# A change to a kernel

A Trainium2 kernel in raw Bass. Each change is traced through the code before it is run; then its result is given, and at the end why.

## The inputs

From the reference program:

~~~python
D_MODEL = 2048
BATCH = 1
SEQ = 256
DEPTH = 1
HEAD_DIM = 128
N_HEADS_TOTAL = D_MODEL // HEAD_DIM
N_HEADS_A = N_HEADS_TOTAL // 2
N_HEADS_B = N_HEADS_TOTAL - N_HEADS_A
DIFF_QK_DIM = HEAD_DIM // 2
WIDTH_A = N_HEADS_A * HEAD_DIM
WIDTH_B = N_HEADS_B * HEAD_DIM
MIX_WIDTH = WIDTH_A + WIDTH_B
IN_PROJ_WIDTH = 3 * WIDTH_A + 3 * WIDTH_B
DILATED_PATTERNS = ((128, 1), (512, 4), (2048, 16))
D_FF = -(-8 * D_MODEL // (3 * 256)) * 256
ROPE_THETA = 10000.0
RMS_EPS = 1e-6
Q_BLOCK = 128
CHUNK = 64
ROPE_THETA_2 = 500000.0
N_MEM = 256
EPS = 1e-6
MLA_HEADS = 8
MLA_NOPE = 128
MLA_ROPE = 64
MLA_V = 128
MLA_Q_LORA = 512
MLA_KV_LORA = 256
DSA_HEADS = 8
DSA_HEAD_DIM = 128
DSA_ROT = DSA_HEAD_DIM // 4
IDX_HEADS = 16
IDX_DIM = 64
IDX_ROT = IDX_DIM // 4
TOPK_MAX = 256
X_HEADS = 4
X_HEAD_DIM = 128
D_FF_2 = 4 * D_MODEL
MIX_WIDTH_2 = MLA_HEADS * MLA_V + DSA_HEADS * DSA_HEAD_DIM
D_IN = int(sum(IN_SPLITS))
_drawn_inputs = setup_inputs
def setup_inputs(seed=0):
    out = dict(first_inputs(seed))
    for name, value in second_inputs(seed + 1).items():
        if name != "x":
            out[name + "_2"] = value
    return out
def setup_inputs(seed=0):
    import zlib
    import numpy as np
    out = dict(_drawn_inputs(seed))
    spreads = {}
    factors = {'g_out_a': 2.715,
     'lambda_q1': 2.81,
     'lambda_k1': 8.0,
     'lambda_q2': 8.0,
     'g_subln_b': 3.432,
     'g_mix_2': 2.994,
     'g_cq_2': 8.0,
     'g_ckv_2': 8.0,
     'g_cross_2': 8.0,
     'g_mem_2': 8.0,
     'g_mlp_2': 9.739,
     'g_final_2': 7.868}
    for name, (base, spread) in spreads.items():
        noise = np.random.default_rng([zlib.crc32(name.encode()), seed]).standard_normal(out[name].shape)
        drawn = base * np.exp(spread * noise) if base else spread * noise
        out[name] = __import__('jax').numpy.asarray(drawn.astype(out[name].dtype))
    for name, factor in factors.items():
        out[name] = (out[name] * factor).astype(out[name].dtype)
    return out
~~~

## The kernel

This version passes the check below. Parts that the changes do not touch are left out, as marked.

~~~python
import numpy as np
import concourse.bass as bass
from concourse import mybir
F32 = mybir.dt.float32
F32R = mybir.dt.float32r
I32 = mybir.dt.int32
ALU = mybir.AluOpType
ACT = mybir.ActivationFunctionType
AX = mybir.AxisListType.X
P = 128
S = 256
MT = S // P
D = 2048
KD = D // P
DFF1, DFF2 = 5632, 8192
# ... lines 16 to 18 left out
TILE = 1024
# ... lines 20 to 25 left out
KB = 1024
# ... lines 27 to 56 left out
    def next(self, *name):
        self.n += self.step
        self.values[name] = self.n
        return self.sem, self.step
    def at(self, *name):
        return self.sem, self.values[name] if self.counted else 1
    def now(self):
        return self.sem, self.n
class Counting:
    def same(self, *a, **k):
        return self
    matmul = transpose = activation = tensor_tensor = tensor_scalar = scalar_tensor_tensor = tensor_reduce = same
    tensor_copy = reciprocal = memset = max = match_replace = dma_start = wait_ge = then_inc = same
def build(nc, a, out):
    base0 = -(-nc.sbuf_base // 128) * 128
    plan = {}
    at_ = base0
    for name, size in (("raw", 32 * KB), ("whi", 16 * KB), ("wlo", 16 * KB), ("x", 16 * KB), ("h", 32 * KB),
                       ("big", 64 * KB), ("acc", 16 * KB), ("rope", 8 * KB), ("mem", 8 * KB), ("small", 7 * KB + 256)):
        plan[name] = (at_, size)
        at_ += size
    def sb(name, region, off, shape, dt=F32):
        start, size = plan[region]
        n = 4 * int(np.prod(shape))
        assert off + n <= size, (name, off, n, size)
        return nc.alloc_sbuf_tensor_at(name, [P] + list(shape), dt, offset=start + off)
    raw_all = sb("raw", "raw", 0, [RAW, TILE])
    raw = [raw_all[:, r, :] for r in range(RAW)]
    whi = [sb(f"whi{r}", "whi", 4 * KB * r, [TILE], F32R) for r in range(SPLIT)]
    wlo = [sb(f"wlo{r}", "wlo", 4 * KB * r, [TILE], F32R) for r in range(SPLIT)]
    x = sb("x_res", "x", 0, [MT, D])
    h_both = sb("h_both", "h", 0, [2, KD, S], F32R)
    h_hi, h_lo = h_both[:, 0, :, :], h_both[:, 1, :, :]
    acc = [sb(f"ada_acc{i}", "acc", 8 * KB * i, [D]) for i in range(2)]
    kxT = sb("cross_kT", "mem", 0, [4, S])
    vx = sb("cross_v", "mem", 4 * KB, [MT, 512])
    off = [0]
    def small(name, shape, dt=F32):
        t = sb(name, "small", off[0], shape, dt)
        off[0] += -(-4 * int(np.prod(shape)) // 32) * 32
        return t
    ident = small("ident", [P])
    causal = small("causal", [S])
    chunk = small("chunk", [S])
    cols = small("param_cols", [NCOL])
    mod = small("mod_cols", [96])
    gsc = small("gain_cols", [KD])
    trig = small("trig", [2, MT, NROT])
    one = small("one", [1])
    mhalf = small("minus_half", [16])
    sil = small("silu_c", [KD])
    sq = small("sum_of_squares", [32])
    sq2 = small("root_mean_square", [32])
    nm = [small(f"neg_max{i}", [8]) for i in range(2)]
    den = [small(f"denominator{i}", [8]) for i in range(2)]
    rden = [small(f"reciprocal{i}", [8]) for i in range(2)]
    lam = small("lam", [4])
    posf = small("pos_f", [2 * MT])
    posi = small("pos_i", [2 * MT], I32)
    wi = small("w_idx", [MT, 16])
    m8 = small("max8", [8])
    proj = sb("proj", "big", 0, [MT, IN1])
    dilated = sb("dilated", "big", 62 * KB, [S])
    norm_x = [sb(f"norm_x{m}", "big", 8 * KB * m, [D]) for m in range(MT)]
    norm_f = sb("norm_f", "big", 16 * KB, [8, S])
    x_T = sb("x_T", "h", 16 * KB, [KD, S])
    rope_a = [sb("rope_t", "rope", 0, [TILE])] + [sb(f"rope_u{i}", "rope", 4 * KB + 2 * KB * i, [512]) for i in range(2)]
    gate_row = sb("gate_row", "big", 50 * KB, [D])
    diag = {2: sb("diag2", "h", 8 * KB, [KD, P])}
    bias_row = sb("gate_bias", "rope", 0, [D])
    gain_row = sb("gate_gain_rows", "acc", 0, [D])
    ones_sq = sb("ones_sq", "big", 63 * KB, [P])
    hid1 = sb("hidden1_T", "big", 0, [DFF1 // P, S])
    hid2 = sb("hidden2_T", "big", 0, [DFF2 // P, S])
    sg1 = sb("silu_gate", "big", 58 * KB, [MT, BANK])
    up_lo = [sb(f"up_low_part{i}", "acc", 8 * KB * i, [4, S]) for i in range(2)]
    up_sum = [sb(f"up_sum{i}", "acc", 8 * KB * i + 4 * KB, [4, S]) for i in range(2)]
    row_root = sb("root_in_all_rows", "mem", 0, [S])
    root_diag = sb("root_diagonals", "mem", KB, [MT, P])
    ones_up = sb("ones_for_root", "mem", 2 * KB, [P])
# ... lines 137 to 143 stand in the diff
    y_part = [sb("y_first_half", "acc", 0, [MT, TILE]), sb("y_second_half", "h", 20 * KB, [MT, TILE])]
    vec1 = sb("vec_rows1", "h", 0 * KB, [P])
    vec2 = sb("vec_rows2", "h", 1 * KB, [P])
    inv = sb("inv_freq", "h", 2 * KB, [NROT])
    ang = sb("angles", "h", 3 * KB, [MT, NROT])
    rnd = sb("turns", "h", 5 * KB, [MT, NROT])
    angr = sb("reduced", "h", 7 * KB, [2, MT, NROT])
    lamv = sb("lambda_rows", "h", 10 * KB, [4, 64])
    sil_t = sb("silu_tmp", "h", 11 * KB, [KD])
    post_tmp = [sb(f"post_tmp{m}", "big", (24 + 8 * m) * KB, [D]) for m in range(MT)]
    half_junks = [sb(f"half_junk{m}", "h", (24 + 4 * m) * KB, [TILE]) for m in range(MT)]
    mixb_hi = sb("mix_b_hi", "big", 16 * KB, [8, S], F32R)
    mixb_lo = sb("mix_b_lo", "big", 40 * KB, [8, S], F32R)
    memt = sb("mem_rows", "h", 16 * KB, [MT, D])
    mem_hi = sb("mem_hi", "big", 24 * KB, [KD, S], F32R)
    mem_lo = sb("mem_lo", "big", 40 * KB, [KD, S], F32R)
    junk_m = sb("junk_m", "big", 16 * KB, [D])
    kx = sb("cross_k", "big", 56 * KB, [MT, 512])
    work1 = [sb(f"w1_{n}", "big", (48 + o) * KB, [w]) for n, o, w in (("qT", 0, TILE), ("kT", 4, TILE), ("s0", 8, 512), ("s1", 10, TILE))]
    pj = sb("proj_2", "big", 0, [MT, IN2])
    qiT = sb("q_idx_T", "big", 40 * KB, [8, P])
    rel = [sb("idx_relu0", "big", 44 * KB, [4, S]), sb("idx_relu1", "acc", 0, [4, S])]
    cq_hi = sb("cq_hi", "big", 48 * KB, [6, S], F32R)
    cq_lo = sb("cq_lo", "big", 54 * KB, [6, S], F32R)
    cq_junk = sb("cq_junk", "rope", 0, [512])
    score = sb("score", "acc", 4 * KB, [S])
    kept = sb("score_left", "acc", 5 * KB, [S])
    rope_c = [sb("rope_t2", "acc", 6 * KB, [256])] + [sb(f"rope_v{i}", "acc", 7 * KB + KB // 2 * i, [128]) for i in range(2)]
    krT = sb("k_rope_T", "acc", 10 * KB, [S])
    kiT = sb("k_idx_T", "acc", 12 * KB, [S])
    twin = sb("keys_twice", "acc", 13 * KB, [MT, 2, 64])
    selb = sb("selection", "acc", 14 * KB, [MT, S])
    mla_k0 = sb("mla_k0", "rope", 0, [MT, 512])
    mla_v0 = sb("mla_v0", "rope", 4 * KB, [MT, 512])
    KM = [mla_k0[:, :, :], pj[:, :, O_QD + 512:O_QD + 1024]]
    VM = [mla_v0[:, :, :], pj[:, :, O_KD + 512:O_KD + 1024]]
    QM = [pj[:, :, O_VD:O_VD + 512], pj[:, :, O_VD + 512:O_VD + 1024]]
    qr = sb("mla_q_rope", "big", 60 * KB, [MT, 8, 64])
    qrT = sb("q_rope_T", "acc", 8 * KB, [2, S])
    kept_o = sb("dsa_0_o_T", "big", 60 * KB, [4, S])
    work2 = [sb(f"w2_{n}", region, o * KB, [TILE]) for n, region, o in (("qT", "big", 40), ("kT", "big", 44), ("s0", "acc", 0), ("s1", "big", 48))]
    work3 = [sb(f"w3_{n}", "big", o * KB, [TILE]) for n, o in (("qT", 32), ("pT", 36), ("s0", 52), ("s1", 56))]
    mix0 = [sb("mix_0_hi", "rope", 0, [4, S], F32R), sb("mix_0_lo", "rope", 4 * KB, [4, S], F32R)]
    mix1 = [sb("mix_1_hi", "big", 52 * KB, [4, S], F32R), sb("mix_1_lo", "big", 56 * KB, [4, S], F32R)]
    qx = sb("cross_q", "big", 0, [MT, 512])
    ox_hi = sb("cross_o_hi", "big", 8 * KB, [4, S], F32R)
    ox_lo = sb("cross_o_lo", "big", 12 * KB, [4, S], F32R)
    g_row = sb("g_final_rows", "acc", 0, [D])
    ps = nc.alloc_psum_tensor("ps", [P, 8, BANK], F32)
    def r32(ap):
        return ap.bitcast(F32)
    weights = []
    def col_tiles(w, nk, c0, width=BANK):
        n0 = len(weights)
        for j in range(nk // 2):
            rows = w[2 * j * P:(2 * j + 2) * P, c0:c0 + width]
            weights.append((rows.rearrange("(k p) n -> p k n", p=P), width))
        return n0
    UNIT = {}
    class Sevens:
        def __init__(self, name, w, nk, pairs):
            self.name, self.n0, self.pairs, self.units = name, len(weights), pairs, []
            for half in range(2):
                for q in range(nk // 2):
                    for kt in (2 * q, 2 * q + 1):
                        weights.append((w[kt * P:(kt + 1) * P, half * TILE:(half + 1) * TILE], 0))
                    if q in pairs:
                        self.units += [(half, pairs.index(q), part) for part in range(4)]
                        weights.extend([(None, 0), (None, 0)])
                    else:
                        self.units += [(half, None, 2 * q), (half, None, 2 * q + 1)]
            self.half, self.all = [u[0] for u in self.units].index(1), len(self.units)
            self.at = {u: i for i, u in enumerate(self.units) if u[1] is not None}
            with_rows = [i for i, (_, s, part) in enumerate(self.units) if s is None or part in (0, 3)]
            self.slot = {i: k % 4 for k, i in enumerate(with_rows)}
            self.was = {i: with_rows[k - 4] for k, i in enumerate(with_rows) if k >= 4}
            for i, u in enumerate(self.units):
                UNIT[self.n0 + i] = (self, *u)
    def seven_tiles(name, w, nk, pairs):
        d = Sevens(name, w, nk, pairs)
        return d.n0, d
    def row_tiles(w, *orders):
        n0 = len(weights)
        for half, order in enumerate(orders):
            for kt in order:
                weights.append((w[kt * P:(kt + 1) * P, half * TILE:(half + 1) * TILE], 0))
        return n0
    N_KC = col_tiles(a["w_k_cross_2"][0], KD, 0)
    N_VC = col_tiles(a["w_v_cross_2"][0], KD, 0)
    WIN_C = [3072, 3584, 4096, 4608, 5120, 5632, 0, 1024, 2048, 512, 1536, 2560]
    N_IN = len(weights)
    for c in range(4):
        for col in WIN_C[:3]:
            col_tiles(a["w_in"][0][4 * c * P:(4 * c + 4) * P, :], 4, col)
    for col in WIN_C[3:]:
        col_tiles(a["w_in"][0], KD, col)
    MIX_ORDER = [*range(8, 16), *range(8)]
    N_WO = row_tiles(a["w_out"][0], MIX_ORDER, MIX_ORDER)
    N_GATE, N_UP1 = [], []
    for i in range(DFF1 // BANK):
# ... lines 244 to 251 stand in the diff
    SLOTS2 = []
    def slot_2(kind, i, w, nk, c0, width=BANK):
        SLOTS2.append((kind, i, len(weights), nk, width))
        col_tiles(w, nk, c0, width)
    def in2_slot(s):
        slot_2("in2", s, a["w_in_2"][0], KD, W2_C[s], CKR if s == 1 else BANK)
        if s == 1:
            for n in range(len(weights) - 8, len(weights)):
                j = n - len(weights) + 8
                w_also[n] = (a["w_in_2"][0][2 * j * P:(2 * j + 2) * P, O_KI:IN2].rearrange("(k p) n -> p k n", p=P), CKR)
                weights[n] = (weights[n][0], CKR + KIW)
    for s in range(5):
        in2_slot(s)
    for i in range(4):
        slot_2("kvb", i, a["w_kvb_2"][0], 2, BANK * i)
    for i in range(4):
        slot_2("qb", i, a["w_qb_2"][0], 4, 384 * i, 384)
    for s in range(5, 10):
        in2_slot(s)
    N_W2 = SLOTS2[0][2]
    MLA_HEAD = (0, 2, 1, 3)
    MIX2_ORDER = [*MLA_HEAD, *(4 + h for h in MLA_HEAD), *range(8, KD)]
    N_WO2 = row_tiles(a["w_out_2"][0], MIX2_ORDER, MIX2_ORDER)
    BEAT2 = N_W2 + 24
    slot2_at = {n0 - BEAT2: x for x, (_, _, n0, _, _) in enumerate(SLOTS2)}
    slot2_of = {n - BEAT2: x for x, (_, _, n0, nk, _) in enumerate(SLOTS2) for n in range(n0, n0 + nk // 2)}
    IN2_X = {i: x for x, (kind, i, _, _, _) in enumerate(SLOTS2) if kind == "in2"}
    QB_X = {i: x for x, (kind, i, _, _, _) in enumerate(SLOTS2) if kind == "qb"}
    QX_ORDER = [(0, 0), (0, 1), (1, 0), (0, 2), (0, 3), (1, 1), (1, 2), (1, 3)]
    N_QX = len(weights)
    for half, j in QX_ORDER:
# ... lines 283 to 289 stand in the diff
    ADA += [(part, kt, half) for part in range(2, 6) for kt in range(KD) for half in range(2)]
    PART_AT = {part: 32 * part for part in range(2, 6)}
    ACC_OF = (0, None, 1, 1, 0, 1)
    ada_at = {n: [] for n in range(N_END)}
    ADA_FIRST = [0, 1, 2, 3, 4, 5]
    for i in range(6, 64):
        ada_at[(i - 6) // 2].append(i)
    BUSY = (26, 27, 33, 34, 41, 52, 63, 66, 67, 74, 82, 85, 88, 89, 94, 96, 98, 99, 104, 105)
    TWICE = (101, 103, 107, 109, 111, 113, 117, 120)
    free = sorted([t for t in range(15, 123) if t not in BUSY] + list(TWICE))
    for i in range(96):
        ada_at[N_IN + free[i]].append(64 + i)
    for i in range(32):
        ada_at[N_GATE[0] + 2 * i + 8].append(160 + i)
    IN_LAST = (4, 12, 20, 28)
    STARTS = {"B0": 36, "B1": 47, "B2": 58, "B3": 69, "A0": 80, "A1": 91}
    BEFORE = {"B1": "B0", "B2": "B1", "B3": "B2", "A0": "B3", "A1": "A0"}
    V_SLOT = {"B0": 4, "B1": 4, "B2": 5, "B3": 5, "A0": 8, "A1": 11}
    MIX_AT = {"B0": (81, 2), "B1": (84, 2), "A0": (93, 0), "A1": (104, 4)}
    IDX_STARTS = (5, 16)
    STARTS2 = {"M0": 30, "M1": 41, "D0": 52, "D1": 64}
    BEFORE2 = {"M1": "M0", "D0": "M1", "D1": "D0"}
    MIX2_AT = {"M0": 39, "M1": 50, "D0": 68, "D1": 73}
    MIX2_KTS = {"M0": range(0, 4), "M1": range(4, 8), "D0": range(8, 12), "D1": range(12, 16)}
    H_IN, H_FFN, H_W2, H_QX, H_UP = range(5)
    FFN_BANKS = {0: (2, 3, 4, 5), 1: (6, 7, 2, 3), "both": (None,) * 4 + (4, 5, 6, 7)}
    def ffn_rows(m):
        return slice(0, S) if m == "both" else slice(m * P, (m + 1) * P)
    BANKS = {"attn": ((0, 2), (4, 6)), "ffn": ((0, 6), (2, 4)), "mix": ((0, 2), (4, 6)), "cross": ((0, 2), (4, 6)), "mlp": ((0, 4), (2, 6))}
    X_BANKS = {H_W2: [(0, 1), (6, 7), (2, 3), (4, 5)], H_QX: [(0, 1), (2, 3), (2, 3), (4, 5)], H_UP: [(0, 1), (2, 3), (2, 3), (6, 7)]}
    UP_BANKS = ((0, 1, 4, 5), (2, 3, 6, 7))
    X_SLOT = {"mix": 8, "cross": 12, "mlp": 8, "final": 12}
    LAST_SLOT = 16
    def last_piece(b):
        return x[:, 1, TILE + b * BANK:TILE + (b + 1) * BANK], ps[:, BANKS["mlp"][1][1] + b, :]
    fetches = []
    w_fetch, ada_fetch = {}, {}
    def fetch_weight(n):
        w_fetch[n] = len(fetches)
        fetches.append(("w", n))
    def fetch_ada(i):
        ada_fetch[i] = len(fetches)
        fetches.append(("ada", i))
    for i in ADA_FIRST[:4]:
        fetch_ada(i)
    fetch_weight(0)
    for i in ADA_FIRST[4:]:
        fetch_ada(i)
    fetch_weight(1)
    for n in range(N_END):
        if n + 2 < N_END and weights[n + 2][0] is not None:
            fetch_weight(n + 2)
        for i in ada_at[n]:
            fetch_ada(i)
    def pair_blocks(n):
        r = w_fetch[n] % RAW
        assert r % 2 == 0 and w_fetch[n + 1] % RAW == r + 1
        return raw_all[:, r:r + 2, :].rearrange("p r (b n) -> p (r b) n", b=2)
    def weight_source(n):
        d, half, s, part = UNIT.get(n, (None, 0, None, 0))
        if s is None:
            return raw[w_fetch[n] % RAW][:, 0:2 * weights[n][1] or TILE]
        if part > 1:
            return b_sums[d.name][:, 2 * part - 4:2 * part - 2, :]
        rb = pair_blocks(n - part)
        return (rb[:, 0:4:2, :], rb[:, 3, :])[part]
    def weight_part(ring, n):
        t = ring[n % SPLIT]
        if n in UNIT and UNIT[n][2] is not None:
            return t[:, 0:BANK] if UNIT[n][3] == 1 else t[:, :].rearrange("p (b n) -> p b n", b=2)
        return t[:, 0:2 * weights[n][1] or TILE]
    HIDDEN = {"ffn": hid1, "mlp": hid2}
    def row_source(d, i):
        _, s, part = d.units[i]
        hid = HIDDEN[d.name]
        if s is None:
            return hid[:, part, :], slice(0, S)
        kt = 2 * d.pairs[s]
        return (hid[:, kt:kt + 2, 0:P], slice(0, S)) if part == 0 else (hid[:, kt + 1, P:S], slice(0, P))
    def row_part(ring, d, i):
# ... lines 370 to 378 left out
    s_srch, s_srcl = signal("s_src_hi"), signal("s_src_lo")
# ... lines 380 to 527 left out
    def pool_program(G):
# ... lines 529 to 583 left out
        for name in ("cross", "mlp"):
            rows_of_halves(name, (X_SLOT[name], X_SLOT[name] + 2))
        rows_of_halves("final", (X_SLOT["final"], X_SLOT["final"] + 2), (0,))
        s0 = X_SLOT["final"] + 1
        G.wait_ge(*s_sqs.at("final", 1, 0))
        G.wait_ge(*s_sqs.at("final", 1, 1, 0))
        own(G.tensor_tensor(sq[:, s0:s0 + 1], sq[:, s0:s0 + 1], sq[:, s0 + 2:s0 + 3], ALU.add))
        G.wait_ge(*s_sqs.at("final", 1, 1, 1))
        own(G.tensor_tensor(sq[:, s0:s0 + 1], sq[:, s0:s0 + 1], sq[:, LAST_SLOT:LAST_SLOT + 1], ALU.add))
        root(s0, 1, 1.0 / D, "final", 1)
    def tensor_program(T):
# ... lines 595 to 622 left out
        def seven_products(d, i):
# ... lines 624 to 627 left out
            if i in d.slot:
                T.wait_ge(*s_srcl.at(d.name, i))
                rows = lambda c: (src_hi[d.slot[i]][:, c * P:(c + 1) * P], src_lo[d.slot[i]][:, c * P:(c + 1) * P])
            sums = lambda k: (a_hi[s][:, k, :], a_lo[s][:, k, :])
            if part == 0:
                if s == 0 and half == 0:
                    T.wait_ge(*(s_ups.at(15) if d is D2 else s_hide.at(1, 10)))
                elif s == 0:
                    for m in range(MT):
                        T.wait_ge(*(s_xa.at(4, m, 0) if d is D2 else s_yadd.at(m, 0)))
# ... lines 638 to 650 left out
        def seven_stage(d, hook=None):
            parts = lambda i: (src_hi[d.slot[i]], src_lo[d.slot[i]])
            for i in range(d.all - 4):
# ... lines 654 to 662 left out
                T.wait_ge(*s_srcl.at(d.name, i))
                T.wait_ge(*s_lo.at(n))
                half_tile(d.name, n, half, *parts(i), range(MT), i in (0, d.half), i == d.half - 1).then_inc(*s_mm.next(n))
            for i in range(d.all - 4, d.all):
                T.wait_ge(*s_srcl.at(d.name, i))
# ... lines 668 to 698 left out
        def ada_sums(part, bank, quarters=(0, 1, 2, 3)):
            for q in quarters:
                if q == 0:
                    T.wait_ge(*s_ada.at(PART_AT[part] + 31))
                for k in range(4 * q, 4 * q + 4):
                    ins = T.matmul(ps[:, bank, k:k + 1], acc[ACC_OF[part]][:, k * P:(k + 1) * P], one[:, :], start=True, stop=True)
                if q == 3:
                    ins.then_inc(*s_adat.next(part))
        def ada_block_sums(c, q):
# ... lines 708 to 710 left out
            for b in (2 * q, 2 * q + 1):
                col = ps[:, 6 + c % 2, b:b + 1]
                c_b = slice((c % 2) * TILE + b * P, (c % 2) * TILE + (b + 1) * P)
                T.matmul(col, acc[0][:, c_b], one[:, :], start=True, stop=False)
                ins = T.matmul(col, acc[1][:, c_b], one[:, :], start=False, stop=True)
# ... lines 716 to 906 left out
        def ffn_sums(half, quarters=range(4)):
            for q in quarters:
                for k in range(2 * q, 2 * q + 2):
                    for i, part in enumerate((3, 4)):
                        kt = 8 * half + k
                        ins = T.matmul(ps[:, half, 8 * i + k:8 * i + k + 1], acc[ACC_OF[part]][:, kt * P:(kt + 1) * P], one[:, :], start=True, stop=True)
# ... lines 913 to 953 left out
        def gate_sums(r):
            for i in range(2):
                c = (2 * r + i) * BANK
                ins = T.matmul(ps[:, 6 + i, :], ones_sq[:, :], acc[ACC_OF[5]][:, c:c + BANK], start=True, stop=True)
# ... lines 958 to 1175 left out
        for i in range(DFF2 // BANK):
# ... lines 1177 to 1194 left out
        seven_stage(D2)
    def scalar_program(A):
        def ahead(to, state=[0]):
# ... lines 1198 to 1247 left out
        def row_hi(d, i):
# ... lines 1249 to 1253 left out
            if half == 0 and s is not None and part == 1:
                A.wait_ge(*s_asum.at(d.name, s))
                A.activation(a_hi[s][:, :, :], a_sums[d.name][:, :, :], ACT.Copy).then_inc(*s_ash.next(d.name, s))
        def first_product(d, c):
            for half in range(2):
                i = d.at[half, len(d.pairs) - 1, 3]
                if c == i + 1:
                    A.wait_ge(*s_mm.at(d.n0 + i))
                    A.wait_ge(*s_lo.at(d.n0 + i))
                    dst = b_sums["mlp"][:, 0, :] if d.name == "mlp" else y_part[half][:, 0, 0:BANK]
# ... lines 1264 to 1268 left out
        def x_square(i, name, m, c, junk):
            A.wait_ge(*s_xa.at(i, m, c))
            A.wait_ge(*s_sqs.now())
            square(x_half(m, c), X_SLOT[name] + 2 * c + m, junk, name, m, c)
# ... lines 1273 to 1542 left out
        for t in range(-24, N_WO2 - BEAT2):
# ... lines 1544 to 1547 left out
            if t in (-23, -21, -19, -18):
                k = (-23, -21, -19, -18).index(t)
                x_square(1, "mix", k // 2, k % 2, x_junk[k // 2][:, :])
# ... lines 1551 to 1555 left out
        for c in range(29):
# ... lines 1557 to 1561 left out
            if c in (19, 20):
                x_square(2, "cross", c - 19, 0, x_junk[c - 19][:, :])
# ... lines 1564 to 1571 left out
            A.activation(u["qT"][:, 0:2 * S], ps[:, u["bank"], :], ACT.Copy).then_inc(*s_qke.next(u["name"], "done"))
        def cross_exp(u, t):
            A.wait_ge(*s_ng.at(u["name"], t))
            for i in range(2):
                sc, c = u["sc"][t][:, i * S:(i + 1) * S], 2 * t + i
                ins = A.activation(sc, sc, ACT.Exp, bias=nm[u["g"]][:, c:c + 1], scale=u["scale"], accum_out=den[u["g"]][:, c:c + 1])
            ins.then_inc(*s_ex.next(u["name"], t))
        def cross_p(u, t):
            A.wait_ge(*s_pt.at(u["name"], t))
            A.activation(u["pT"][t][:, 0:4 * P], ps[:, u["bank"] + t, :], ACT.Copy).then_inc(*s_pe.next(u["name"], t))
        def cross_o(u):
            A.wait_ge(*s_o.at(u["name"], 1))
            A.activation(ox_hi[:, 2 * u["g"]:2 * u["g"] + 2, :].rearrange("p k n -> p (k n)"), ps[:, u["bank"], :], ACT.Copy).then_inc(*s_oxh.next(u["g"]))
        for q in range(8):
            if q == 5:
                cross_post(CROSS[0])
            if q == 7:
                cross_exp(CROSS[0], 0)
            ahead(N_QX + q + (0, 1, 3, 3, 3, 3, 3, 3)[q])
            if q in (1, 2):
                h_group(H_QX, 1 + q, X_BANKS[H_QX], g_cross, None)
            if q in (3, 4):
                x_square(2, "cross", q - 3, 1, x_junk[q - 3][:, :])
            if q == 5:
                cross_q(CROSS[0])
        cross_exp(CROSS[0], 1)
        cross_p(CROSS[0], 0)
        cross_post(CROSS[1])
        cross_p(CROSS[0], 1)
        cross_q(CROSS[1])
        ahead(N_OX + 3)
        cross_o(CROSS[0])
        cross_exp(CROSS[1], 0)
        cross_exp(CROSS[1], 1)
        for t in range(MT):
            cross_p(CROSS[1], t)
        ahead(N_OX + 4)
        cross_o(CROSS[1])
        g_mlp = cols[:, C_GMLP:C_GMLP + 16]
        ahead(N_OX + 7)
        for g in range(2):
            h_group(H_UP, g, X_BANKS[H_UP], g_mlp, None)
        ahead(N_UP2[0])
        for m in range(MT):
            x_square(3, "mlp", m, 0, x_junk[m][:, :])
        def up_low(i):
            A.wait_ge(*s_mm.at(N_UP2[i] + 7))
            if i > 1:
                A.wait_ge(*s_ups.at(i - 2))
            for a in range(2):
                ins = A.activation(up_lo[i % 2][:, 2 * a:2 * a + 2, :], up_half(i, a, S), ACT.Copy)
            ins.then_inc(*s_upr.next(i))
        def hidden_square(i):
            A.wait_ge(*s_uph.at(i))
            A.activation(hid2[:, 4 * i:4 * i + 4, :], up_sum[i % 2][:, :, :], ACT.Square).then_inc(*s_hide.next(2, i))
        for i in range(DFF2 // BANK):
            for j in range(8):
                ahead(N_UP2[i] + j + ((1, 1, 2, 2, 3, 3, 3, 3)[j] if i == 0 else 3))
                if i == 0 and j in (1, 2):
                    h_group(H_UP, 1 + j, X_BANKS[H_UP], g_mlp, None)
                if i == 0 and j in (3, 4):
                    x_square(3, "mlp", j - 3, 1, x_junk[j - 3][:, :])
                if i == 15 and j > 5:
                    A.wait_ge(*s_hide.at(2, 14))
                    row_hi(D2, j - 6)
                if i and j == 0:
                    if i == 1:
                        A.wait_ge(*s_rsp.at())
                        A.activation(row_root[:, :], ps[:, 2, 0:S], ACT.Copy).then_inc(*s_rrow.next())
                    up_low(i - 1)
                if i and j == 3:
                    hidden_square(i - 1)
        up_low(15)
        for c in range(D2_ALL - 3):
            if c + 2 < D2_ALL:
                row_hi(D2, c + 2)
            ahead(min(N_D2 + c + 3, N_END - 1))
            first_product(D2, c)
            if c == 3:
                hidden_square(15)
# ... lines 1652 to 1658 stand in the diff
        A.wait_ge(*s_rsq.at("final", 0))
        A.wait_ge(*s_fin.at("xg", 0))
        A.activation(x_half(0, 0), xg[:, 0, :], ACT.Copy, scale=root(0)).then_inc(*s_fina.next(0))
        for b in range(2):
            A.wait_ge(*s_xa.at(4, 1, 1, b))
            A.wait_ge(*s_sqs.now())
            square(last_piece(b)[0], (X_SLOT["final"] + 3, LAST_SLOT)[b], out_junk[1][:, 0:BANK], "final", 1, 1, b)
        A.wait_ge(*s_rsq.at("final", 1))
        A.wait_ge(*s_fin.at("xg", 1))
        for b in range(2):
            c_b = slice(b * BANK, (b + 1) * BANK)
            A.activation(x[:, 1, c_b], xg[:, 1, c_b], ACT.Copy, scale=root(1)).then_inc(*s_fina.next(1, b))
    def vector_program(V):
        def low(to, state=[0]):
            for n in range(state[0], min(to, N_END - 1) + 1):
                d, half, s, part = UNIT.get(n, (None, 0, None, 0))
                if s is not None and part == 0:
                    weight_sums(d, half, s, n)
                V.wait_ge(*s_hi.at(n))
                V.tensor_tensor(weight_part(wlo, n), weight_source(n), r32(weight_part(whi, n)), ALU.subtract).then_inc(*s_lo.next(n))
            state[0] = max(state[0], to + 1)
        def weight_sums(d, half, s, n):
            rb, b_sum = pair_blocks(n), b_sums[d.name]
            for f in (w_fetch[n], w_fetch[n + 1]):
                V.wait_ge(*s_raw[f % RAW].at(f))
            own(V.tensor_tensor(b_sum[:, 0:2, :], rb[:, 0:4:3, :], rb[:, 1:2, :].to_broadcast([P, 2, BANK]), ALU.add))
            own(V.tensor_tensor(b_sum[:, 2, :], b_sum[:, 0, :], rb[:, 3, :], ALU.add))
            V.tensor_tensor(b_sum[:, 3, :], b_sum[:, 2, :], rb[:, 2, :], ALU.add).then_inc(*s_bsum.next(d.name, half, s))
        def row_sums(d, s):
            kt, hid, a_sum = 2 * d.pairs[s], HIDDEN[d.name], a_sums[d.name]
            own(V.tensor_tensor(a_sum[:, 0:2, :], hid[:, kt, :].rearrange("p (m n) -> p m n", m=2), hid[:, kt:kt + 2, P:S], ALU.subtract))
            own(V.tensor_tensor(a_sum[:, 2, :], a_sum[:, 1, :], hid[:, kt, 0:P], ALU.subtract))
            V.tensor_tensor(a_sum[:, 3, :], a_sum[:, 2, :], hid[:, kt + 1, 0:P], ALU.add).then_inc(*s_asum.next(d.name, s))
        def row_lo(d, i):
            half, s, part = d.units[i]
            if half == 0 and s is not None and part == 0:
                row_sums(d, s)
            if i in d.slot:
                V.wait_ge(*s_srch.at(d.name, i))
                V.tensor_tensor(row_part(src_lo, d, i), row_source(d, i)[0], r32(row_part(src_hi, d, i)), ALU.subtract).then_inc(*s_srcl.next(d.name, i))
            if half == 0 and s is not None and part == 1:
                V.wait_ge(*s_ash.at(d.name, s))
                V.tensor_tensor(a_lo[s][:, :, :], a_sums[d.name][:, :, :], r32(a_hi[s][:, :, :]), ALU.subtract).then_inc(*s_asl.next(d.name, s))
        def products_into_x(half, step):
            b_sum, other = b_sums["mlp"], BANKS["mlp"][1 - half]
            c0 = half * TILE
            first, second = (x[:, :, c0 + b * BANK:c0 + (b + 1) * BANK] for b in range(2))
            if step == 0:
                V.wait_ge(*s_fixe.at("mlp", half))
                own(V.tensor_tensor(b_sum[:, 1, :], ps[:, other[0] + 1, :], b_sum[:, 0, :], ALU.add))
                own(V.tensor_tensor(b_sum[:, 2, :], ps[:, other[1], :], b_sum[:, 1, :], ALU.add))
            elif step == 1:
                own(V.tensor_tensor(second, second, ps[:, other[1] + 1:other[1] + 2, :].to_broadcast([P, MT, BANK]), ALU.add))
                V.tensor_tensor(second, second, b_sum[:, 1:3, :], ALU.subtract).then_inc(*s_fix.next("mlp", half))
            else:
                V.wait_ge(*s_fix.at("mlp", half))
                own(V.tensor_tensor(first, first, b_sum[:, 0:3:2, :], ALU.add))
        def products_into_y(half, step):
            y, w2, other = y_part[half], b_sums["ffn"][:, 1, :], BANKS["ffn"][1 - half]
            h_bank = ps[:, other[1] + 1, :]
            if step == 0:
                V.wait_ge(*s_fixe.at("ffn", half))
                own(V.tensor_tensor(w2, ps[:, other[0] + 1, :], y[:, 0, 0:BANK], ALU.add))
                own(V.tensor_tensor(y[:, 1, 0:BANK], ps[:, other[1], :], w2, ALU.add))
            elif step == 1:
                V.tensor_tensor(y[:, 0, BANK:], h_bank, w2, ALU.subtract)
                V.tensor_tensor(y[:, 1, BANK:], h_bank, y[:, 1, 0:BANK], ALU.subtract).then_inc(*s_fix.next("ffn", half))
                V.wait_ge(*s_fix.at("ffn", half))
        def y_add(m, half):
            V.wait_ge(*(s_mm.at(D1.n0 + D1.half - 1) if half == 0 else s_y.at("ffn", 0) if m == 0 else s_mm.at(D1.n0 + D1.all - 1)))
            V.tensor_tensor(in_banks(y_part[half][:, m, :]), in_banks(y_part[half][:, m, :]), y_half("ffn", m, half), ALU.add).then_inc(*s_yadd.next(m, half))
        def ada(i):
            part, kt, half = ADA[i]
            f = ada_fetch[i]
            V.wait_ge(*s_raw[f % RAW].at(f))
            dst = acc[ACC_OF[part]][:, half * TILE:(half + 1) * TILE]
            src, c = raw[f % RAW][:, :], sil[:, kt:kt + 1]
            if kt == 0:
                V.wait_ge(*(s_adat.at("in", 3) if part in (2, 4) else s_adat.at(2) if part == 3 else s_adat.at("ffn", 1)))
                V.tensor_scalar(dst, src, c, None, ALU.mult).then_inc(*s_ada.next(i))
# ... lines 1739 to 1741 left out
        def ada_block(i):
# ... lines 1743 to 1745 left out
            dst, src, w = acc[kt % 2][:, (c % 2) * TILE:(c % 2 + 1) * TILE], raw[f % RAW][:, :], sil[:, kt:kt + 1]
# ... lines 1747 to 2045 left out
        for i in range(DFF1 // BANK):
            for j in range(8):
# ... lines 2048 to 2052 left out
                if i == 5 and j == 4:
                    V.wait_ge(*s_grow.at())
                    V.wait_ge(*s_ada.at(191))
                    V.tensor_tensor(acc[1][0:1, :], acc[1][0:1, :], bias_row[0:1, :], ALU.add).then_inc(*s_bias.next())
# ... lines 2057 to 2256 left out
        for i in range(DFF2 // BANK):
            for j in range(8):
# ... lines 2259 to 2261 left out
                if i == 15 and j > 5:
                    row_lo(D2, j - 6)
                if i == 0 and j == 5:
                    V.memset(ones_up[:, :], 1.0)
                    for m in range(MT):
                        V.wait_ge(*s_rsq.at("mlp", m))
                        ins = V.tensor_scalar(root_diag[:, m, :], ident[:, :], sq2[:, X_SLOT["mlp"] + m:X_SLOT["mlp"] + m + 1], None, ALU.mult)
# ... lines 2269 to 2275 left out
        for c in range(D2_ALL - 2):
            row_lo(D2, c + 2)
            low(min(N_D2 + c + 2, N_END - 1))
            if c in (D2_HALF + 1, D2_HALF + 2):
                x_add(4, "mlp", c - D2_HALF - 1, 0, N_D2, D2_HALF)
            for half in range(2):
                step = c - D2.at[half, len(D2.pairs) - 1, 3] - 2
                if 0 <= step < 3:
                    products_into_x(half, step)
            if c in (D2.at[1, 2, 3] + 2, D2.at[1, 2, 3] + 3):
                m = c - D2.at[1, 2, 3] - 2
                V.wait_ge(*s_mm.at(N_D2 + D2.at[1, 1, 3]))
                V.wait_ge(*s_gfin.at())
                V.wait_ge(*s_sqs.at("final", m, 0))
                V.tensor_tensor(xg[:, m, :], x_half(m, 0), g_row[:, 0:TILE], ALU.mult).then_inc(*s_fin.next("xg", m))
        root = lambda m: sq2[:, X_SLOT["final"] + m:X_SLOT["final"] + m + 1]
        x_add(4, "mlp", 0, 1, N_D2, D2_HALF)
        V.wait_ge(*s_rsq.at("final", 0))
        V.scalar_tensor_tensor(x_half(0, 1), x_half(0, 1), root(0), g_row[:, TILE:], ALU.mult, ALU.mult).then_inc(*s_fin.next(0, 1))
        for b in range(2):
            cols_b, bank = last_piece(b)
            V.wait_ge(*(s_mm.at(N_END - 1) if b else s_y.at("mlp", 1)))
            V.tensor_tensor(cols_b, cols_b, bank, ALU.add).then_inc(*s_xa.next(4, 1, 1, b))
        V.wait_ge(*s_rsq.at("final", 1))
# ... lines 2300 to 2312 left out
_INS = ["x", "c", "positions", "w_ada", "b_ada", "g_pre_attn", "w_in", "g_out_a", "lambda_q1", "lambda_k1", "lambda_q2",
        "lambda_k2", "g_subln_b", "w_out", "g_post_attn", "g_pre_ffn", "w_gate", "w_up", "w_down", "g_post_ffn",
        "mem_2", "positions_2", "g_mix_2", "w_in_2", "g_cq_2", "g_ckv_2", "w_qb_2", "w_kvb_2", "w_out_2", "g_cross_2",
        "g_mem_2", "w_q_cross_2", "w_k_cross_2", "w_v_cross_2", "w_o_cross_2", "g_mlp_2", "w_up_2", "w_down_2",
# ... lines 2317 to 2331 left out
~~~

## The check

Each version is built for the chip and then run in the instruction-level simulator with its race detector on. The run must end, and the outputs must be finite and agree with the reference within bounds. A version can fail by a data race, a semaphore race, a deadlock, NaN or inf, wrong values, a read of memory that it has not written, or a refusal by the build. The simulator fills memory that was never written with NaN and refuses most reads of bytes that still belong to an earlier tile. The race detector takes semaphore waits and drains, with what follows from them, as order. Queue order serves between TensorE's matmuls and transposes, except in the row-tile case below; on another engine it does not order a compute instruction's write after an earlier compute instruction's read, whatever the distance. It also counts as data races, when nothing orders them, two engines on one PSUM bank and 32-partition quadrant, reads included; two matmuls from different row tiles of one tiling mode into one bank and quadrant; and two Pool instructions in which different Q7 cores both read or both write the same 16 partitions, the cores being counted from each operand's start partition. A wait on an engine's compute instruction covers its earlier compute instructions. Most reads of SBUF or PSUM bytes last written under another tensor's name are refused, padding included.

## Change 1, to the kernel above

~~~diff
--- before.py
+++ after.py
@@ -137,7 +137,7 @@
     src_hi = [sb(f"src_hi{i}", "rope", KB * i, [S], F32R) for i in range(4)]
     src_lo = [sb(f"src_lo{i}", "rope", 4 * KB + KB * i, [S], F32R) for i in range(4)]
     x_junk = [sb(f"x_junk{m}", "big", (24 + 4 * m) * KB, [TILE]) for m in range(MT)]
-    out_junk = [sb(f"out_junk{m}", "acc", (8 + 4 * m) * KB, [TILE]) for m in range(MT)]
+    out_junk = [sb(f"out_junk{m}", "big", 4 * m * KB, [TILE]) for m in range(MT)]
     xg = sb("x_gained", "h", 0, [MT, TILE])
     b_sums = {"ffn": sb("weight_block_sums1", "acc", 8 * KB, [4, BANK]), "mlp": sb("weight_block_sums", "mem", 0, [4, BANK])}
     a_sums = {"ffn": sb("row_block_sums1", "big", 44 * KB, [4, P]), "mlp": sb("row_block_sums", "h", 28 * KB, [4, P])}
@@ -244,8 +244,8 @@
         N_GATE.append(col_tiles(a["w_gate"][0], KD, i * BANK))
         N_UP1.append(col_tiles(a["w_up"][0], KD, i * BANK))
     N_D1, D1 = seven_tiles("ffn", a["w_down"][0], DFF1 // P, (3, 7, 11, 14, 17))
-    a_hi = [sb(f"row_sums_hi{s}", "h", 4 * KB * s, [4, P], F32R) for s in range(7)]
-    a_lo = [sb(f"row_sums_lo{s}", "h", 4 * KB * s + 2 * KB, [4, P], F32R) for s in range(7)]
+    a_hi = [sb(f"row_sums_hi{s}", *(("h", 4 * KB * s) if s < 7 else ("acc", (4 * s - 20) * KB)), [4, P], F32R) for s in range(9)]
+    a_lo = [sb(f"row_sums_lo{s}", *(("h", 4 * KB * s + 2 * KB) if s < 7 else ("acc", (4 * s - 20) * KB + 2 * KB)), [4, P], F32R) for s in range(9)]
     W2_C = [O_QI, O_CKV, O_QI + 512, O_CQ, O_QD, O_KD, O_VD, O_QD + 512, O_KD + 512, O_VD + 512]
     CKR, KIW = O_QD - O_CKV, IN2 - O_KI
     w_also = {}
@@ -283,7 +283,7 @@
         weights.append((a["w_q_cross_2"][0][4 * j * P:(4 * j + 4) * P, half * S:(half + 1) * S].rearrange("(k p) n -> p k n", p=P), BANK))
     N_OX = row_tiles(a["w_o_cross_2"][0], range(4), range(4))
     N_UP2 = [col_tiles(a["w_up_2"][0], KD, i * BANK) for i in range(DFF2 // BANK)]
-    N_D2, D2 = seven_tiles("mlp", a["w_down_2"][0], DFF2 // P, (3, 7, 11, 15, 18, 22, 25))
+    N_D2, D2 = seven_tiles("mlp", a["w_down_2"][0], DFF2 // P, (3, 6, 9, 12, 15, 18, 21, 23, 25))
     N_END = len(weights)
     D2_HALF, D2_ALL = D2.half, D2.all
     ADA = [(None, c, kt) for c in range(4) for kt in range(KD)]
@@ -1652,7 +1652,8 @@
                 A.wait_ge(*s_hide.at(2, 15))
                 A.dma_start(g_row[:, :], a["g_final_2"].rearrange("(o d) -> o d", o=1).to_broadcast([P, D])).then_inc(*s_gfin.next())
             if c in (D2_HALF + 4, D2_HALF + 5):
-                x_square(4, "final", c - D2_HALF - 4, 0, out_junk[c - D2_HALF - 4][:, :])
+                A.wait_ge(*s_srcl.at("mlp", D2_HALF + 3))
+                x_square(4, "final", c - D2_HALF - 4, 0, out_junk[0][:, :])
         row_hi(D2, D2_ALL - 1)
         root = lambda m: sq2[:, X_SLOT["final"] + m:X_SLOT["final"] + m + 1]
         x_square(4, "final", 0, 1, out_junk[0][:, :])
~~~

### Trace

1. Hunks in order.
 - `out_junk[m]` moves from `acc` at 8+4m KB to `big` at 4m KB.
 - `a_hi`/`a_lo` grow from 7 to 9. Numbers 7 and 8 sit in `acc`: hi at 8 and 12 KB, lo at 10 and 14 KB.
 - D2 pairs become (3, 6, 9, 12, 15, 18, 21, 23, 25), nine of them.
 - ScalarE gains a wait on `s_srcl.at("mlp", D2_HALF + 3)`, and both early final squares use `out_junk[0]`.

2. Space. `a_lo[8]` ends at 14+2 = 16 KB, exactly the size of `acc`. `g_row` takes 0 to 8 KB there, so it is disjoint. In `h`, `a_hi[6]`/`a_lo[6]` end at 28 KB, where `a_sums["mlp"]` starts. The `sb` assert holds.

3. Unit numbers. One half has 64 + 2*9 = 82 units, so D2_HALF = 82 and D2_ALL = 164. Pair q=3 is units 6-9, q=6 is 14-17, q=21 is 54-57, q=23 is 60-63, q=25 is 66-69.

4. Can the assert `r % 2 == 0` in `pair_blocks` fail? Each q fetches exactly two tiles, paired or not, and the `None` entries fetch none. The last `ada` fetch is tied to `N_GATE[0] + 70`, long before. Parity at each q is that of N_D2, which pair 3 already required. The assert holds.

5. `acc` 8-16 KB earlier held `up_lo[1]` and `up_sum[1]`. Their last use is i=15: `hidden_square(15)` at c == 3 waits for `s_uph`, and ScalarE then waits for `s_hide.at(2, 15)`. `a_hi[7]` is written near unit 61. VectorE's `a_lo[7]` follows `s_ash`, so it inherits that order. The consumer of `up_lo` is left out, but `s_uph` stands behind it. No printed line writes these bytes during half 1, now that `out_junk` is gone.

6. `out_junk[0]` covers `hid2` tiles kt 0-3. In half 1 these are units 82-85, all plain since q=0,1 are unpaired. VectorE reads them in `row_lo`, the last at unit 85 = D2_HALF+3, which is in `d.slot`. The new wait names that unit. ScalarE's own `row_hi` reads precede `s_srch`, which VectorE awaited before incrementing `s_srcl`, so the write after ScalarE's read is ordered too. Pair sums read kt 6 and up, and only in half 0.

7. Can the new wait hang? ScalarE reaches it at c=86; VectorE runs `row_lo(85)` at c=83, needing `row_hi(85)`, issued by ScalarE at c=83. No cycle.

8. Both squares write `out_junk[0]`; `x_square` waits on `s_sqs.now()`, closing the write-write order. `out_junk[1]` now covers kt 4 and 5, units 86 and 87. It is written after `s_xa.at(4, 1, 1, b)`, an increment behind every `row_lo`. Neither junk is read.

9. Spacing 2 is new: after part 3 at n3 (say 57) the next pair starts at n3+3 = 60. `weight_sums` overwrites `b_sum[:, 0:2, :]`, read by VectorE's own `wlo` at n3-1 = 56. Queue order does not cover write after read. `s_hi.at(n3+2)` reaches only the matmul of n3-2 over a four-slot ring, which is too early. In half 0 `row_sums` has an `own` in between. In half 1 it does not run, so another chain is needed.

10. That chain exists. `row_lo(n3+3)` precedes `low(n3+3)` and waits on `s_srch(n3+3)`. ScalarE issues that `row_hi` at c = n3+1, after `ahead(n3+3)` at c = n3, whose `whi` slot needs the matmul of n3-1, which needs `s_lo(n3-1)`. The bodies of `ahead` and `seven_products` are left out, but the slot reuse requires those waits. The first `own` then covers the part 3 read at n3 before rows 2 and 3 are written. ScalarE's reads were awaited through `s_hi`.

11. `a_sums` in half 0: `row_sums` at n3+3 overwrites what `a_lo` read at n3-2. `s_hi(n3+2)` leads to the matmul of n3-2 and so to `s_lo(n3-2)`, issued after that `a_lo`. It is ordered with nothing to spare.

12. `xg` covers `a_hi`/`a_lo` 0 and 1. D2.at[1,2,3] = 82+25 = 107, so it is written at c=109 and 110 after the matmul of D2.at[1,1,3] = 99, the last user of pair 1. The last pair is still q=25, leaving 12 units of each half for `first_product` and `products_into_x`, as its code needs.

13. Values: each pair is an algebraic rewrite with sums in hi and lo parts, indexed by `len(d.pairs)`. Two more add little rounding.

14. Forecast: a pass. The riskiest access is the half 1 overwrite of `b_sum[:, 0:2, :]` at spacing 2, closed by `V.wait_ge(*s_srch.at(d.name, i))`. The remaining doubt is the omitted ring and release code.

Verdict before the run: it passes the check (chance of passing: 82 in 100).

### Result

The version passed the check.

## Why change 1 passed

A near version read memory that it had not written, or went out of bounds:

~~~text
RuntimeError: Attempt to read data for sbuf tensor hidden2_T_102 (id: 59) accessed memory that's potentially conflicting with
  - row_sums_hi7_197 (line 82, 
~~~

From that version to this one:

~~~diff
--- before.py
+++ after.py
@@ -138,5 +138,5 @@
     src_lo = [sb(f"src_lo{i}", "rope", 4 * KB + KB * i, [S], F32R) for i in range(4)]
     x_junk = [sb(f"x_junk{m}", "big", (24 + 4 * m) * KB, [TILE]) for m in range(MT)]
-    out_junk = [sb(f"out_junk{m}", "acc", (8 + 4 * m) * KB, [TILE]) for m in range(MT)]
+    out_junk = [sb(f"out_junk{m}", "big", 4 * m * KB, [TILE]) for m in range(MT)]
     xg = sb("x_gained", "h", 0, [MT, TILE])
     b_sums = {"ffn": sb("weight_block_sums1", "acc", 8 * KB, [4, BANK]), "mlp": sb("weight_block_sums", "mem", 0, [4, BANK])}
@@ -245,6 +245,6 @@
         N_UP1.append(col_tiles(a["w_up"][0], KD, i * BANK))
     N_D1, D1 = seven_tiles("ffn", a["w_down"][0], DFF1 // P, (3, 7, 11, 14, 17))
-    a_hi = [sb(f"row_sums_hi{s}", *(("h", 4 * KB * s) if s < 7 else ("big", (28 + 4 * s) * KB)), [4, P], F32R) for s in range(9)]
-    a_lo = [sb(f"row_sums_lo{s}", *(("h", 4 * KB * s + 2 * KB) if s < 7 else ("big", (28 + 4 * s) * KB + 2 * KB)), [4, P], F32R) for s in range(9)]
+    a_hi = [sb(f"row_sums_hi{s}", *(("h", 4 * KB * s) if s < 7 else ("acc", (4 * s - 20) * KB)), [4, P], F32R) for s in range(9)]
+    a_lo = [sb(f"row_sums_lo{s}", *(("h", 4 * KB * s + 2 * KB) if s < 7 else ("acc", (4 * s - 20) * KB + 2 * KB)), [4, P], F32R) for s in range(9)]
     W2_C = [O_QI, O_CKV, O_QI + 512, O_CQ, O_QD, O_KD, O_VD, O_QD + 512, O_KD + 512, O_VD + 512]
     CKR, KIW = O_QD - O_CKV, IN2 - O_KI
@@ -1653,5 +1653,6 @@
                 A.dma_start(g_row[:, :], a["g_final_2"].rearrange("(o d) -> o d", o=1).to_broadcast([P, D])).then_inc(*s_gfin.next())
             if c in (D2_HALF + 4, D2_HALF + 5):
-                x_square(4, "final", c - D2_HALF - 4, 0, out_junk[c - D2_HALF - 4][:, :])
+                A.wait_ge(*s_srcl.at("mlp", D2_HALF + 3))
+                x_square(4, "final", c - D2_HALF - 4, 0, out_junk[0][:, :])
         row_hi(D2, D2_ALL - 1)
         root = lambda m: sq2[:, X_SLOT["final"] + m:X_SLOT["final"] + m + 1]
~~~

The change adds two pairs, so `a_hi`/`a_lo` 7 and 8 need bytes from late in half 0 (units 61 and 67) until the matmuls of half 1 have read them. `hid2` fills all 64 KB of `big`, and both halves read every one of its tiles.

The near version placed number 7 at `(28 + 4 * s) * KB` = 56 KB of `big`, over tiles kt 56 and 57 (`a_hi[7]`) and 58 and 59 (`a_lo[7]`). `a_hi[7]` is written around unit 61, but kt 56 is first split at unit 74. The message names this: `hidden2_T` read where `row_sums_hi7` had been written. The exact instruction is likely the split of kt 56.

Here `("acc", (4 * s - 20) * KB)` gives 8 to 16 KB of `acc`, whose last printed users in this stage's lead-in are `up_lo[1]` and `up_sum[1]`; `g_row` stays in 0 to 8 KB. The old `out_junk` would have overwritten those sums in half 1, so it moves onto dead `hid2` tiles. `out_junk[0]` covers kt 0 to 3, last read at unit 85, and `A.wait_ge(*s_srcl.at("mlp", D2_HALF + 3))` waits for that unit.

The deciding rule, from the message and the stated check, is that most reads of bytes last written under another tensor's name are refused, a split of a `hid2` tile included.

The trace in hindsight. The forecast was right. Steps 5 and 6 decided it: the new sums take bytes whose former users are finished, and the scratch takes `hid2` tiles 0 to 3 only after unit 85. One detail of step 8 is wrong: `out_junk[1]` is 4 KB and covers kt 4 to 7, and only the write through `[:, 0:BANK]` is confined to kt 4 and 5; the ordering it gives still holds. Recounted: D2_HALF is 64 + 18 = 82, the pairs at q=21, 23 and 25 start at units 54, 60 and 66, and 107, 99 and the 12 trailing units hold. Step 5 rests on the left-out consumer of `up_lo`; steps 9 to 11 rest on the left-out bodies of `ahead`, `seven_products` and `own`. The pass settles those doubts for the simulator only; a chip run is not run. The trace did not spell out that `big` has no free `hid2` tile during half 0, because half 1 reads every `hid2` tile again.

To carry over. When more partial sums are kept across a stage, place them by lifetime: list every later read of the bytes they cover, including the second pass over the same operand, and move any scratch that shares the new place behind a wait on the last reader of its own new bytes.
